# A change to a kernel

A Trainium2 kernel in raw Bass. Each change is traced through the code before it is run; then its result is given, and at the end why.

## The inputs

From the reference program:

~~~python
D_MODEL = 1024
BATCH = 1
SEQ = 256
DEPTH = 1
D_MIX = D_MODEL
HEAD_DIM = 64
RET_WIDTH = D_MIX // 2
SB_WIDTH = D_MIX - RET_WIDTH
N_RET_HEADS = RET_WIDTH // HEAD_DIM
N_SB_HEADS = SB_WIDTH // HEAD_DIM
RET_CHUNK = 128
SB_BLOCK = 128
ROPE_BASE = 10000.0
IN_COLS = 4 * RET_WIDTH + 3 * SB_WIDTH
N_KEYS = 128
N_EXPERTS = N_KEYS * N_KEYS
PEER_HEADS = 8
PEER_TOPK = 16
PEER_QDIM = 256
PEER_HALF = PEER_QDIM // 2
PEER_BLOCK = 128
EPS = 1e-6
N_ATTN_HEADS = 8
N_KV_GROUPS = 2
HEADS_PER_GROUP = N_ATTN_HEADS // N_KV_GROUPS
ATTN_WIDTH = N_ATTN_HEADS * HEAD_DIM
CONV_WIDTH = D_MODEL - ATTN_WIDTH
KV_WIDTH = N_KV_GROUPS * HEAD_DIM
N_BRANCH = 3
CMP_BLOCK = 32
CMP_STRIDE = 16
CMP_HIDDEN = 4 * HEAD_DIM
SEL_BLOCK = 64
SEL_TOPK = 16
WINDOW = 512
Q_BLOCK = 128
CONV_K = 3
D_FF = 4 * D_MODEL
IN_WIDTH = ATTN_WIDTH + 6 * KV_WIDTH + N_BRANCH * N_ATTN_HEADS + 3 * CONV_WIDTH
NEG = -1e30
FORCE_BONUS = 1e4
_drawn_inputs = setup_inputs
def setup_inputs(seed=0):
    out = dict(first_inputs(seed))
    for name, value in second_inputs(seed + 1).items():
        if name != "x":
            out[name + "_2"] = value
    return out
def setup_inputs(seed=0):
    import zlib
    import numpy as np
    out = dict(_drawn_inputs(seed))
    spreads = {}
    factors = {'g_mix_norm_2': 3.368,
     'g_q_2': 8.0,
     'g_k_2': 8.0,
     'b_cmp1_2': 8.0,
     'b_cmp2_2': 38.911,
     'g_out_2': 4.856,
     'g_ffn_norm_2': 4.425}
    for name, (base, spread) in spreads.items():
        noise = np.random.default_rng([zlib.crc32(name.encode()), seed]).standard_normal(out[name].shape)
        drawn = base * np.exp(spread * noise) if base else spread * noise
        out[name] = __import__('jax').numpy.asarray(drawn.astype(out[name].dtype))
    for name, factor in factors.items():
        out[name] = (out[name] * factor).astype(out[name].dtype)
    return out
~~~

## The kernel

This version passes the check below. Parts that the changes do not touch are left out, as marked.

~~~python
from contextlib import ExitStack
import numpy as np
import concourse.bass as bass
from concourse import mybir
ALU = mybir.AluOpType
ACT = mybir.ActivationFunctionType
AX = mybir.AxisListType
F32 = mybir.dt.float32
F32R = mybir.dt.float32r
U32 = mybir.dt.uint32
I32 = mybir.dt.int32
P = 128
NB = 2
T = NB * P
D = 1024
KC = D // P
HD = 64
NH = 8
HW = NH * HD
CHUNK = 512
SLOT = KC * CHUNK
PARTS = 4
PART = SLOT // PARTS
RING = 2
# ... lines 25 to 27 left out
NKEY = 128
NE = NKEY * NKEY
EF = CHUNK // NKEY
# ... lines 31 to 43 left out
DFF = 4096
# ... lines 45 to 54 left out
def constants():
    i = np.arange(P)
    parts = {
# ... lines 58 to 74 left out
    parts["freq"] = np.tile(np.float32(10000.0) ** (-np.arange(half, dtype=np.float32) / np.float32(half)), (P, 1))
    parts["iota"] = np.tile(np.arange(NKEY), (P, 1))
    at, out = 0, []
# ... lines 78 to 92 left out
R_Q, R_K, R_V, R_G, S_Q, S_K, S_V = range(7)
WIN = (S_Q, S_K, R_Q, R_K, S_V, R_V, R_G)
ADA_FIRST = 4
ADA_SECOND = (6, 7, 8, 9)
ADA_GATE1 = (4, 5)
ADA_GATE2 = (10, 11)
ADA = ADA_SECOND + ADA_GATE1 + ADA_GATE2
GROUPS = CHUNK // P
M_SHIFT, M_SCALE, M_SHIFT2, M_SCALE2 = 0, KC, 3 * KC, 4 * KC
G_1, G_2, G_MIX, G_OUT, G_FFN = range(5)
STREAM = (
# ... lines 104 to 111 left out
NTH = {(k, j): n for n, (k, j, _) in enumerate(STREAM)}
def emptied():
    found, count, place = {}, {"act": 0, "dve": 0}, 0
# ... lines 115 to 125 left out
EMPTIED = emptied()
# ... lines 127 to 129 left out
        self.eng, self.sem, self.n = eng, sem, 0
# ... lines 131 to 137 left out
def two_blocks(nc, a, out, stop=None):
    ctx = ExitStack()
    with ctx:
        def sb(name, shape, dt=F32):
            return ctx.enter_context(nc.sbuf_tensor(name, shape, dt))
        def sem(name):
            return ctx.enter_context(nc.semaphore(name))
# ... lines 145 to 150 left out
        pages = sb("pages", [P, 4 * D])
# ... lines 152 to 154 left out
        modc = sb("modc", [P, 5 * KC])
# ... lines 156 to 161 left out
        adab = sb("adab", [P, 6 * KC])
# ... lines 163 to 165 left out
        st = sb("st", [P, 10, 16])
# ... lines 167 to 186 left out
        ps = ctx.enter_context(nc.psum_tensor("ps", [P, 8, 512], F32))
# ... lines 188 to 195 left out
        proj = arena[:, 0:NB * 3584].rearrange("p (b n) -> p b n", b=NB)
        qT = arena[:, 7168:8192].rearrange("p (c t) -> p c t", c=4)
        kT = arena[:, 8192:9216].rearrange("p (c t) -> p c t", c=4)
        tiles = arena[:, 9216:15360].rearrange("p (k n) -> p k n", k=4)
        ada_places = [pages[:, :], arena[:, 0:4096], arena[:, 4096:8192], arena[:, 8192:12288]]
        trig = arena[:, 15360:15488].rearrange("p (f b n) -> p f b n", f=2, b=NB)
        ang = late[:, 512:576].rearrange("p (b n) -> p b n", b=NB)
        turns = late[:, 576:704].rearrange("p (f b n) -> p f b n", f=2, b=NB)
# ... lines 204 to 219 left out
        acts = [v.rearrange("p (f t) -> p f t", f=EF) for v in
# ... lines 221 to 257 left out
        pcT = spare[:, 1024:1536].rearrange("p (b g t) -> p b g t", b=NB, g=NG)
        pcs = spare[:, 1536:1792].rearrange("p (c n) -> p c n", n=CSTEP)
        cst = spare[:, 1792:1840].rearrange("p (k c) -> p k c", k=3)
        uT = arena[:, 4096:6144].rearrange("p (s f t) -> p s f t", s=2, f=4)
        ld_ident, ld_const, ld_x, ld_pos, ld_c, ld_gain, ld_early, ld_keys, ld_gates, ld_late, ld_cmp = (
# ... lines 263 to 268 stand in the diff
        split_lo = sem("split_lo")
        split_lo_pool = sem("split_lo_pool")
# ... lines 271 to 277 stand in the diff
        late_free ksum zrms zstd kv_ready kv_copied blk_ready hdn hdn_out kcmp kvar kstd kcn_ready vcmp_out kct_copied
        s_done s_max p_ready p_masked p_sum pt_done pt_out o_done o_out cs_done c_max c_exp c_ready c_tr c_out co_done co_out
        u_ready u_shifted conv_out fvar fstd relu_done u2_ready fin x_out stored choose0 choose1""".split()
        S = {n: sem(n) for n in names}
        gates_stored = [sem(f"gates_stored{k}") for k in range(2)]
        gates_landed = [sem(f"gates_landed{k}") for k in range(2)]
        block = ctx.enter_context(nc.Block())
# ... lines 285 to 294 stand in the diff
        sum_place.update({j: spare[:, D + n * CHUNK:D + (n + 1) * CHUNK] for n, j in enumerate(ADA_GATE2)})
        def summed(j):
            return list(sum_place).index(j) + 1
        def stands(eng, kind, j):
            n = NTH[kind, j]
            if kind in RAW:
                eng.wait_ge(w_used, RAW_BEFORE[n + 1])
            else:
                eng.wait_ge(parts_used, SPLIT_BEFORE[n + 1])
        def slot_left(eng, n):
            if STREAM[n][0] in RAW:
                eng.wait_ge(w_used, RAW_BEFORE[n + 1])
            elif n in BY_POOL:
                eng.wait_ge(split_lo_pool, SPLIT_BEFORE[n + 1] - POOL0)
            else:
                eng.wait_ge(split_lo, rests(SPLIT_BEFORE[n + 1]))
# ... lines 311 to 314 left out
        def part_of(kind, raw, u, cols=CHUNK):
# ... lines 316 to 319 left out
        def split_part(kind, v, u, cols=CHUNK):
# ... lines 321 to 353 left out
        @block.sync
        def _(sp):
            sp.dma_start(csilu[:, 0, :], a["c"]).then_inc(ld_c, 16)
            sp.dma_start(adab[:, :], a["ada_b"]).then_inc(ld_c, 16)
            sp.dma_start(adab_rows[:, :], a["ada_b_rows"]).then_inc(ld_c, 16)
# ... lines 359 to 375 stand in the diff
                if n >= RING:
                    slot_left(sp, n - RING)
                cols = slice(j * CHUNK, (j + 1) * CHUNK)
                if kind == "dn":
                    src, dst = a["peer_down"][j * P:(j + 1) * P, :], slot
                elif kind == "cmp":
                    src = a["w_cmp1"][j].rearrange("(m p) n -> p m n", p=P)
                    dst = slot.rearrange("p (m n) -> p m n", n=CF)
                elif kind == "down":
                    src = a["w_down"][cols, :].rearrange("(f p) n -> p f n", p=P)
                    dst = slot.rearrange("p (f n) -> p f n", n=D)
                else:
                    w = a[{"win": "w_in", "wout": "w_out", "wq": "w_query", "win2": "w_in2",
                           "wo": "w_o", "up": "w_up"}[kind]]
                    last = min((j + 1) * CHUNK, w.shape[1])
                    src = w[:, j * CHUNK:last].rearrange("(k p) n -> p k n", p=P)
# ... lines 392 to 398 stand in the diff
            sp.dma_start(const[:, hi:], a["const"][:, hi:]).then_inc(ld_const, 16)
            sp.dma_start(posi[:, :], a["positions"].rearrange("(b p) -> p b", p=P),
                         allow_slow_non_contiguous=True).then_inc(ld_pos, 16)
            sp.dma_start(spare[:, :], a["decay"]).then_inc(ld_early, 16)
            sp.dma_start(rgain, a["ret_gain"].partition_broadcast(P)).then_inc(ld_early, 16)
            for k, name in enumerate(("sb_q", "sb_k", "sb_out", "g_q")):
                sp.dma_start(small[:, k, :], a[name].partition_broadcast(P)).then_inc(ld_early, 16)
            sp.dma_start(small[:, 4:7, :].rearrange("p k d -> p (k d)"),
                         a["g_k"].partition_broadcast(P)).then_inc(ld_early, 16)
            sp.dma_start(peT[:, :, :], a["pe"]).then_inc(ld_cmp, 16)
# ... lines 409 to 421 stand in the diff
                weights(n)
            def expert_slots(i, k):
                down, up = slot_parts(i)
                if has_down(i):
                    par, _ = ring_turn(i, 0)
                    if isinstance(i, int):
                        slot_left(sp, NTH["dn", i + LEAD] - RING)
                    elif k == 0:
                        slot_left(sp, down_next - RING)
                        sp.wait_ge(split_lo, rests(down - PARTS))
                    else:
                        sp.wait_ge(split_lo, rests(down - PARTS))
# ... lines 434 to 438 left out
                sp.wait_ge(split_lo, rests(up - PARTS))
# ... lines 440 to 446 left out
            sp.wait_ge(S["late_free"], 1)
            sp.dma_start(late[:, 0:3 * HW], a["conv_w"].partition_broadcast(P)).then_inc(ld_late, 16)
            for n in range(first_late + RING, len(STREAM)):
                weights(n)
            for b in range(NB):
                sp.wait_ge(S["x_out"], b + 1)
                sp.dma_start(out[b * P:(b + 1) * P, :], x_tok[:, b, :]).then_inc(S["stored"], 16)
            sp.wait_ge(S["stored"], 16 * NB)
        @block.tensor
        def _(pe):
            def slot(n, inner):
                pe.wait_ge(w_in_slot[n % RING], 16 * (n // RING + 1))
# ... lines 459 to 476 stand in the diff
            def ada_bias(j, bank):
                pe.matmul(ps[:, bank, :], ident[0:12, j:j + 1].to_broadcast([12, P]), adab_rows[:, :],
                          start=False, stop=True).then_inc(S["ada_used"], 1)
            def ada_gate1(j, bank):
                w = ada_landed(pe, j)
                for k in range(KC):
                    pe.matmul(ps[:, bank, :], csilu[:, 1, k:k + 1].to_broadcast([P, P]), w[:, k, :],
                              start=(k == 0), stop=False)
                ada_bias(j, bank)
            def ada_gate2(j, bank):
                pe.wait_ge(S["ada_summed"], summed(j))
# ... lines 488 to 513 left out
            def row_part(u, first, last):
                hi, lo = (v[:, u, :].rearrange("p (s n) -> p s n", n=512) for v in (w_hi, w_lo))
                for b in range(NB):
                    t = slice(b * P, (b + 1) * P)
                    for half in range(2):
                        o = ps[:, 4 + 2 * b + half, :]
                        pe.matmul(o, a_hi[:, u, t], hi[:, half, :], start=first, stop=False, skip_group_check=True)
# ... lines 521 to 530 stand in the diff
                    token_part(kind, u, bank, width(kind, j))
            def by_columns(kind, j):
                n = NTH[kind, j]
                bank = free_banks(n)
                for u in range(PARTS):
                    split_landed(n, u)
                    column_part(bank, u)
            def turn_round(src, what):
# ... lines 539 to 542 left out
                mm.then_inc(S["tr_done"], 1)
            def turn_h(count, src, scale=lambda b, k: b):
                for b in range(NB):
                    pe.wait_ge(S["h_ready"], count - 1 + b)
                    for k in range(KC):
                        at = 4 * 512 + k * T + b * P
                        mm = pe.matmul(psf[:, at:at + P], src(b, k), diag[:, scale(b, k), :], start=True, stop=True)
                        if b == 1 and k % 4 == 3:
                            mm.then_inc(S["h_turned"], 1)
            def turn_x(count):
                turn_h(count, lambda b, k: x_tok[:, b, k * P:(k + 1) * P])
            def h_stands(rounds, half):
                pe.wait_ge(S["h_split"], 2 * rounds - 1 + half)
            def copied(r):
                pe.wait_ge(S["tr_copied_act"], r)
                pe.wait_ge(S["tr_copied_dve"], r)
            def head_scores(bank, b4):
                for n, (jb, ib) in enumerate(PAIRS):
                    for c in range(4):
                        lo = HD * b4
                        mm = pe.matmul(ps[:, bank + n, c * P:(c + 1) * P], kT[lo:lo + HD, c, jb * P:(jb + 1) * P],
                                       qT[lo:lo + HD, c, ib * P:(ib + 1) * P], start=True, stop=True)
                return mm
            def head_values(bank, tile, v, b4):
                for hh in range(4):
                    col = (2 * hh + b4) * HD
                    w = [tile[:, n * 512 + hh * P:n * 512 + (hh + 1) * P] for n in range(3)]
                    pe.matmul(ps[:, bank, hh * HD:(hh + 1) * HD], w[0], v[:, 0, col:col + HD], start=True, stop=True)
                    at = 4 * HD + hh * HD
                    pe.matmul(ps[:, bank, at:at + HD], w[1], v[:, 0, col:col + HD], start=True, stop=False)
                    mm = pe.matmul(ps[:, bank, at:at + HD], w[2], v[:, 1, col:col + HD], start=False, stop=True)
                return mm
            def log_stays(b4):
                ls = tiles[:, 2 * b4 + 1, :].rearrange("p (k n) -> p k n", k=3)
                pe.wait_ge(S["sb_ls"], b4 + 1)
                pe.matmul(ps[:, 4, :], con("after"), ls[:, 0, :], start=True, stop=True)
                pe.matmul(ps[:, 5, :], con("after"), ls[:, 1, :], start=True, stop=False)
                pe.matmul(ps[:, 5, :], ones, ls[:, 2, :], start=False, stop=True)
                pe.matmul(ps[:, 6, :], con("after"), ls[:, 2, :], start=True, stop=True).then_inc(S["sb_cum"], 1)
# ... lines 582 to 630 stand in the diff
                        mm = pe.transpose(psf[:, at:at + P], proj[:, b, k * P:(k + 1) * P], ident)
                mm.then_inc(S["h_turned"], 1)
            h_stands(2, 1)
            by_tokens("wout", 0)
            pe.wait_ge(S["gate_out"], 1)
            by_tokens("wout", 1)
# ... lines 637 to 639 left out
            def key_scores(j):
                pe.wait_ge(emptied_by["act"], emptied_count("wq", j))
# ... lines 642 to 650 left out
            for j in range(1, 4):
# ... lines 652 to 655 left out
                if j == 2:
                    pe.wait_ge(S["gate_out"], 2)
# ... lines 658 to 668 left out
            with pe.Fori(0, T // (2 * OB * OT)) as turn:
                for q in range(2 * OB):
                    pe.wait_ge(S["onehot_ready"], turn * (2 * OB) + (q + 1))
                    if q % 2 == 0:
                        pe.wait_ge(S["spread_out"], turn * OB + (q // 2 + 1))
# ... lines 674 to 682 left out
            def expert_products(i, k):
                down, up = slot_parts(i)
                if has_down(i):
                    pe.wait_ge(emptied_by["act"], i + (out_next - 2))
# ... lines 687 to 689 left out
                for u in range(PARTS):
                    pe.wait_ge(S["a_lo_ready"], i * PARTS + (u + 1))
# ... lines 692 to 730 left out
            def weigh(i):
                br, pt, bank = i // 2, ptile[:, i % 2, :], bank_set(i)
# ... lines 733 to 806 left out
            last = DFF // CHUNK - 1
            for j in range(last + 2):
                if j <= last:
                    by_columns("up", j)
                if j >= 1:
                    for u in range(PARTS):
                        pe.wait_ge(S["a_lo_ready"], (STEPS + j - 1) * PARTS + u + 1)
# ... lines 814 to 816 left out
        def _(act):
            own = Chain(act, act_own)
            def squares(b0, width, view, row):
                for b in range(NB):
                    act.activation(view(b)[1], view(b)[0], ACT.Square,
                                   accum_out=st[:, row, b0 + b:b0 + b + 1]).then_inc(S["sumsq"], 1)
            def add_squares(j, wait, count, junk):
                act.wait_ge(S[wait], count)
                cols = slice(j * CHUNK, (j + 1) * CHUNK)
                for b in range(NB):
                    act.activation(junk[:, b, 0:CHUNK], x_tok[:, b, cols], ACT.Square,
                                   accum_out=st[:, 0, NB * j + b:NB * j + b + 1]).then_inc(S["sumsq"], 1)
            def root(cols, src, dst, wait, count, done):
                act.wait_ge(S[wait], count)
                rows = (cols + 15) // 16
# ... lines 832 to 841 stand in the diff
                        act.copy(a_hi[:, u, :], acts[:, u, :]).then_inc(S["a_hi_ready"], 1)
                    if SPLIT_BEFORE[n]:
                        act.wait_ge(parts_used, SPLIT_BEFORE[n] + u + 1 - PARTS)
                    act.copy(split_part(kind, w_hi, u, width(kind, j)),
                             part_of(kind, wring[:, n % RING, :], u, width(kind, j))).then_inc(split_hi, 1)
            def h_round(r, order=(0, 1), gain=None, full=0):
                for n, half in enumerate(order):
                    cols = slice(half * 4, half * 4 + 4)
                    if full:
                        act.wait_ge(S["h_scaled"], full - 1 + n)
                        ins = act.copy(hT_hi[:, cols, :], h_full[:, cols, :])
                    else:
                        act.wait_ge(S["h_turned"], 2 * r - 1 + n)
# ... lines 855 to 862 left out
            def copy_round(r, dst):
                act.wait_ge(S["tr_done"], r)
                act.copy(dst, psf[:, 4 * 512:6 * 512]).then_inc(S["tr_copied_act"], 1)
            def empty(kind, j, dst, src, func=ACT.Copy, bias=0.0):
                stands(act, kind, j)
                act.activation(dst, src, func, bias=bias).then_inc(emptied_by["act"], 1)
            act.wait_ge(ld_c, 48)
            act.activation(csilu[:, 1, :], csilu[:, 0, :], ACT.Silu).then_inc(S["silu_c"], 1)
            act.wait_ge(ld_x, 16)
            squares(0, D, lambda b: (x_tok[:, b, :], h_tok[:, b, :]), 0)
            root(NB, 1, 2, "var", 1, "std")
# ... lines 874 to 880 stand in the diff
                own(act.activation(t, psf[:, 4 * 512:7 * 512], ACT.Abs))
                own(act.activation(t, t, ACT.Exp, scale=-1.0))
                act.activation(t, t, ACT.Ln, bias=1.0).then_inc(S["sb_L"], 1)
            def weight_exp(b4):
                t = tiles[:, 2 * b4, :]
                act.wait_ge(S["sb_logw"], b4 + 1)
# ... lines 887 to 889 left out
            act.wait_ge(S["angles"], 1)
            act.activation(trig[:, :, :, :], turns, ACT.Sin).then_inc(S["trig_ready"], 1)
# ... lines 892 to 896 left out
            copy_round(1, qT.rearrange("p c t -> p (c t)"))
            log_break(0)
            split("win", S_V)
            take_win(R_K)
            weight_exp(0)
            log_break(1)
# ... lines 903 to 912 stand in the diff
            act.activation(proj[:, :, 3 * HW:4 * HW], proj[:, :, 3 * HW:4 * HW], ACT.Silu).then_inc(S["ret_gate"], 1)
            act.wait_ge(S["ada_used"], ADA_FIRST + ADA.index(ADA_GATE1[-1]) + 1)
            act.copy(GATE1, psf[:, 0:D]).then_inc(S["gate_out"], 1)
            root(16, 4, 6, "var_s", 3, "std_s")
            h_round(2, (1, 0))
            split("wout", 1)
# ... lines 919 to 924 left out
            def take_scores(j):
                bank = 4 + 2 * (j % 2)
# ... lines 927 to 929 left out
            for j in range(4):
                split(*(("wq", j + 1) if j < 3 else ("dn", 0)))
                b0 = pair("wq", j)
                empty("wq", j, qryT[:, 4 * j:4 * j + 4, :].rearrange("p c t -> p (c t)"),
                      psf[:, b0 * 512:b0 * 512 + 1024])
                if j == 1:
                    act.wait_ge(S["ada_used"], ADA_FIRST + len(ADA))
                    act.copy(GATE2, psf[:, 6 * 512:6 * 512 + D]).then_inc(S["gate_out"], 1)
                if j >= 1:
                    take_scores(j - 1)
            def down_gelu(k):
                b0 = 2 * ((EMPTIED[down0][0] + k) % 2)
                act.activation(acts[k % LEAD].rearrange("p f t -> p (f t)"), psf[:, b0 * 512:b0 * 512 + 1024],
                               ACT.Gelu).then_inc(emptied_by["act"], 1)
# ... lines 944 to 963 left out
            with act.Fori(0, T // (4 * TT)) as turn:
                for q in range(4):
                    group, e, u = turn * 4 + q, q % 2, q // 2
                    if e == 0:
                        act.wait_ge(gates_stored[u], turn * 16 + 16)
                    act.wait_ge(S["onehot_used"], turn * 8 + (OB + 2 * q + 2))
# ... lines 970 to 976 left out
            def expert_split(i, k, up, parts, last_up=None):
                par, landed = ring_turn(i, up)
                act.wait_ge(w_in_slot[par], landed)
                for u in range(PARTS):
                    if last_up is not None:
                        act.wait_ge(parts_used, last_up + (u + 1))
                        act.copy(a_hi[:, u, :], acts[k][:, u, :]).then_inc(S["a_hi_ready"], 1)
                    act.wait_ge(parts_used, parts + (u + 1 - PARTS))
# ... lines 985 to 1008 left out
            def take_win2(j):
                b0, n = pair("win2", j), width("win2", j)
# ... lines 1011 to 1064 left out
            act.copy(kcmpT[:, :], ps[:, 7, 256:320]).then_inc(S["kct_copied"], 1)
# ... lines 1066 to 1072 left out
            act.copy(pcT.rearrange("p b g t -> p (b g t)"), ps[:, 4, :]).then_inc(S["c_out"], 1)
            act.wait_ge(S["conv_out"], 1)
            act.wait_ge(S["o_out"], 5)
            for b in range(NB):
                act.activation(tmp[:, b, :], h_tok[:, b, 0:HW], ACT.Square, accum_out=st[:, 0, b:b + 1])
                act.activation(sh1[:, b, :], z[:, b, Z_H:Z_H + HW], ACT.Square, accum_out=st[:, 0, 2 + b:3 + b])\
                    .then_inc(S["sumsq"], 1)
# ... lines 1080 to 1089 left out
            for j in range(DFF // CHUNK + 1):
# ... lines 1091 to 1095 left out
                if j < DFF // CHUNK:
                    b0 = pair("up", j)
                    if j >= 2:
                        act.wait_ge(S["a_lo_ready"], (STEPS + j - 1) * PARTS)
                    empty("up", j, uT[:, j % 2, :, :].rearrange("p f t -> p (f t)"),
                          psf[:, b0 * 512:b0 * 512 + 1024], ACT.Relu)
# ... lines 1102 to 1107 stand in the diff
                src = proj[:, b, 0:2 * HW].rearrange("p (h f d) -> p h f d", f=2, d=HD // 2)
                dst = h_tok[:, b, :].rearrange("p (h f d) -> p h f d", f=2, d=HD // 2)
                sin, cos = (trig[:, f, b, :].unsqueeze(1).to_broadcast([P, 2 * NH, HD // 2]) for f in range(2))
                own(pool.tensor_tensor(dst[:, :, 0, :], src[:, :, 0, :], cos, ALU.mult))
                own(pool.tensor_tensor(rot[0], src[:, :, 1, :], sin, ALU.mult))
                own(pool.tensor_tensor(dst[:, :, 0, :], dst[:, :, 0, :], rot[0], ALU.subtract))
# ... lines 1114 to 1119 stand in the diff
                    hi, lo = (split_part(STREAM[n][0], v, u) for v in (w_hi, w_lo))
                    pool.tensor_tensor(lo, part_of(STREAM[n][0], wring[:, n % RING, :], u), hi, ALU.subtract)\
                        .then_inc(split_lo_pool, 1)
            with pool.Fori(0, T // (2 * OB * OT)) as turn:
                for q in range(2 * OB):
                    e = q % OB
                    pool.wait_ge(S["onehot_raw"], turn * (2 * OB) + (q + 1))
# ... lines 1127 to 1133 left out
            pool.wait_ge(S["h_turned"], 8)
            own(pool.memset(sh1[0:1, 0, :], 0.0))
            own(pool.memset(sh2[0:2, 0, :], 0.0))
            pool.wait_ge(emptied_by["act"], emptied_count("win2", 4))
            u = z[:, :, Z_H:Z_H + HW]
            pool.tensor_tensor(u, z[:, :, Z_C:Z_C + HW], u, ALU.mult).then_inc(S["u_ready"], 1)
# ... lines 1140 to 1145 left out
            pool.wait_ge(emptied_by["act"], emptied_count("win2", 5))
# ... lines 1147 to 1153 left out
            pool.tensor_tensor(u, u, z[:, :, Z_B:Z_B + HW], ALU.mult).then_inc(S["conv_out"], 1)
        @block.vector
        def _(dve):
            own = Chain(dve, dve_own)
            def rstd(turn, n, width):
                dve.tensor_scalar(st[:, 1, 0:n], st[:, 0, 0:n], 1.0 / width, EPS, ALU.mult, ALU.add)\
                    .then_inc(S["var"], 1)
                dve.wait_ge(S["std"], turn)
                own(dve.reciprocal(st[:, 3, 0:n], st[:, 2, 0:n]))
            def copy_round(r, dst):
                dve.wait_ge(S["tr_done"], r)
                dve.tensor_copy(dst, psf[:, 6 * 512:8 * 512]).then_inc(S["tr_copied_dve"], 1)
            def split(kind, j, acts=None, step=None, parts=range(PARTS)):
                n = NTH[kind, j]
                for u in parts:
                    if acts is not None:
                        act_rest(acts, u, step)
                    dve.wait_ge(split_hi, SPLIT_BEFORE[n] + u + 1)
                    hi, lo = (split_part(kind, v, u, width(kind, j)) for v in (w_hi, w_lo))
                    dve.tensor_tensor(lo, part_of(kind, wring[:, n % RING, :], u, width(kind, j)), hi, ALU.subtract)\
                        .then_inc(split_lo, 1)
            def h_round(r, order=(0, 1), gain=None, shift=None):
                if shift is not None:
                    for half in range(2):
                        dve.wait_ge(S["h_turned"], 2 * r - 1 + half)
# ... lines 1179 to 1181 left out
                        ins.then_inc(S["h_scaled"], 1)
                for n, half in enumerate(order):
                    cols = slice(half * 4, half * 4 + 4)
# ... lines 1185 to 1195 left out
                    ins.then_inc(S["h_split"], 1)
            def over_heads(row, n=NH):
                v = st[:, row, 0:NB * n].rearrange("p (b h) -> p b h", b=NB)
                return v.unsqueeze(3).to_broadcast([P, NB, n, HD])
            def head_gain(k, n=NH):
                return small[:, k, :].unsqueeze(1).unsqueeze(1).to_broadcast([P, NB, n, HD])
# ... lines 1202 to 1204 left out
            def scales(turn, n, width, sums, halves=False):
                dve.wait_ge(S["sumsq"], sums)
                if halves:
                    own(dve.tensor_tensor(st[:, 0, 0:n], st[:, 0, 0:n], st[:, 0, n:2 * n], ALU.add))
                rstd(turn, n, width)
                for b in range(NB):
                    for k in range(b, n, NB):
                        ins = dve.tensor_scalar(diag[:, k, :], ident, st[:, 3, k:k + 1], None, ALU.mult)
# ... lines 1213 to 1222 stand in the diff
                dve.wait_ge(S["mod_ready"], turn)
            def sum_rows(j):
                if j in ADA_SECOND[1:]:
                    dve.wait_ge(S["ada_used"], ADA_FIRST + ADA_SECOND.index(j))
                w, s = ada_landed(dve, j), csilu[:, 1, :]
                own(dve.tensor_scalar(w[:, 0, :], w[:, 0, :], s[:, 0:1], None, ALU.mult))
                for k in range(1, KC):
                    ins = dve.scalar_tensor_tensor(w[:, 0, :] if k < KC - 1 else sum_place[j], w[:, k, :], s[:, k:k + 1],
                                                   w[:, 0, :], ALU.mult, ALU.add)
                    if k < KC - 1:
                        own(ins)
                ins.then_inc(S["ada_summed"], 1)
            dve.wait_ge(S["silu_c"], 1)
            for j in range(ADA_FIRST):
# ... lines 1237 to 1243 stand in the diff
            dve.wait_ge(ld_const, 16)
            own(dve.tensor_copy(posf[:, :], posi[:, :]))
            for b in range(NB):
                own(dve.tensor_scalar(ang[:, b, :], con("freq"), posf[:, b:b + 1], None, ALU.mult))
            for f, quarter in enumerate((0.0, 0.25)):
                t = turns[:, f, :, :]
# ... lines 1250 to 1260 left out
            ins.then_inc(S["angles"], 1)
            def sb_norms():
                dve.wait_ge(S["std_s"], 1)
                own(dve.reciprocal(st[:, 8:10, :], st[:, 6:8, :]))
                for k, v in enumerate((sq_, sk_)):
                    own(dve.tensor_tensor(v, v, over_heads(8 + k), ALU.mult))
                    dve.tensor_tensor(v, v, head_gain(k), ALU.mult).then_inc(S["sbq_ready"], 1)
            def sb_logs(b4):
                t = [tiles[:, 2 * b4 + k, :] for k in range(2)]
                zed = psf[:, 4 * 512:7 * 512]
                dve.wait_ge(S["sb_L"], b4 + 1)
# ... lines 1272 to 1278 left out
            def sb_weights(b4):
                t = tiles[:, 2 * b4, :]
                dve.wait_ge(S["sb_cum"], b4 + 1)
                dve.tensor_tensor(t, t, psf[:, 4 * 512:7 * 512], ALU.add).then_inc(S["sb_logw"], 1)
            def sb_mask(b4):
                t = tiles[:, 2 * b4, :]
                mask = con("before").unsqueeze(1).to_broadcast([P, 4, P])
                dve.wait_ge(S["sb_exp"], b4 + 1)
# ... lines 1287 to 1293 left out
            dve.wait_ge(emptied_by["act"], emptied_count("win", S_Q))
# ... lines 1295 to 1300 left out
            dve.wait_ge(emptied_by["act"], emptied_count("win", S_K))
            head_sums(5, sk_, flat)
            dve.tensor_scalar(st[:, 4:6, :], st[:, 4:6, :], 1.0 / HD, EPS, ALU.mult, ALU.add).then_inc(S["var_s"], 1)
# ... lines 1304 to 1308 left out
            split("win", S_V)
            sb_weights(0)
            sb_mask(0)
            sum_rows(8)
            sb_logs(1)
# ... lines 1314 to 1321 stand in the diff
            for b4 in range(2):
# ... lines 1323 to 1360 stand in the diff
            dve.wait_ge(S["ret_gate"], 1)
            yw = proj[:, :, 0:HW]
            own(dve.tensor_tensor(yw, yw, rgain.unsqueeze(1).to_broadcast([P, NB, HW]), ALU.mult))
            dve.tensor_tensor(yw, yw, proj[:, :, 3 * HW:4 * HW], ALU.mult).then_inc(S["y_ready"], 1)
            h_round(2, (1, 0))
            split("wout", 1)
            dve.wait_ge(S["gate_out"], 1)
            for j in range(2):
# ... lines 1369 to 1371 left out
                b0, cols = pair("wout", j), slice(j * CHUNK, (j + 1) * CHUNK)
# ... lines 1373 to 1377 left out
                dve.sem_inc(emptied_by["dve"], 1)
# ... lines 1379 to 1405 left out
            with dve.Fori(0, PH // 2) as turn:
                dve.wait_ge(S["sub_out"], turn + 1)
# ... lines 1408 to 1525 left out
            for v in range(2):
                for hi in range(2):
                    win = kvA[:, v, :, :].rearrange("p g (n m two) -> p two m g n", two=2, m=8)
# ... lines 1529 to 1646 left out
            for j in range(2):
                if j == 1:
                    split("up", 0, parts=range(PARTS - 1))
                b0, cols = pair("wo", j), slice(j * CHUNK, (j + 1) * CHUNK)
# ... lines 1651 to 1719 left out
~~~

## The check

Each version is built for the chip and then run in the instruction-level simulator with its race detector on. The run must end, and the outputs must be finite and agree with the reference within bounds. A version can fail by a data race, a semaphore race, a deadlock, NaN or inf, wrong values, a read of memory that it has not written, or a refusal by the build. The simulator fills memory that was never written with NaN and refuses most reads of bytes that still belong to an earlier tile.

## Change 1, to the kernel above

~~~diff
--- before.py
+++ after.py
@@ -263,6 +263,7 @@
             sem(s) for s in ("ld_ident", "ld_const", "ld_x", "ld_pos", "ld_c", "ld_gain", "ld_early", "ld_keys", "ld_gates",
                              "ld_late", "ld_cmp"))
         ada_in = [sem(f"ada_in{k}") for k in range(ADA_FIRST)]
+        ada_later_in = sem("ada_later_in")
         w_in_slot = [sem(f"w_in_slot{k}") for k in range(RING)]
         w_used = sem("w_used")
         split_hi = sem("split_hi")
@@ -271,7 +272,7 @@
         parts_used = sem("parts_used")
         emptied_by = {"act": sem("emptied_by_act"), "dve": sem("emptied_by_dve")}
         dve_own, act_own, pool_own = sem("dve_own"), sem("act_own"), sem("pool_own")
-        names = """silu_c h_scaled ada_summed ada_used mod_ready gate_out sumsq var std h_ready h_turned h_split tr_done tr_copied_act tr_copied_dve angles trig_ready
+        names = """silu_c h_scaled ada_summed ada_used mod_taken mod_ready gate_out sumsq var std h_ready h_turned h_split tr_done tr_copied_act tr_copied_dve angles trig_ready
         rot_ready ret_scores ret_decayed ret_y ret_y_out ret_gate var_s std_s sbq_ready sb_z sb_abs sb_exp sb_L sb_ls sb_cum
         sb_logw sb_w sb_y sb_y_out y_ready x1_ready qry_ready sub_done sub_out
         tr_hi a_hi_ready a_lo_ready score_max exp_done sel_ready sel_turned cur_ready onehot_raw onehot_ready onehot_used spread_out weighed x2_ready
@@ -285,10 +286,15 @@
         def emptied_count(kind, j):
             return EMPTIED[NTH[kind, j]][2]
         def pair(kind, j):
-            return 0 if kind == "win" else 2 * (EMPTIED[NTH[kind, j]][0] % 2)
+            return 2 * (EMPTIED[NTH[kind, j]][0] % 2)
+        def ada_rows(j):
+            return a["ada_w"][:, j * CHUNK:(j + 1) * CHUNK].rearrange("(k p) n -> p k n", p=P)
         def ada_landed(eng, j):
             first = j < ADA_FIRST
-            eng.wait_ge(ada_in[j if first else 0], 16 if first else 16 * (ADA.index(j) + 2))
+            if first:
+                eng.wait_ge(ada_in[j], 16)
+            else:
+                eng.wait_ge(ada_later_in, 16 * (ADA.index(j) + 1))
             return ada_places[j if first else 0].rearrange("p (k n) -> p k n", n=CHUNK)
         sum_place = {j: ada_places[j][:, 0:CHUNK] for j in range(ADA_FIRST)}
         sum_place.update({j: ada_sum for j in ADA_SECOND})
@@ -359,17 +365,6 @@
             hi = CONST["ones"][1]
             sp.dma_start(const[:, 0:hi], a["const"][:, 0:hi]).then_inc(ld_ident, 16)
             sp.dma_start(x_tok[:, :, :], a["x"].rearrange("(b p) n -> p b n", p=P)).then_inc(ld_x, 16)
-            def ada_weights(j):
-                first = j < ADA_FIRST
-                if not first:
-                    n = ADA.index(j)
-                    if n and ADA[n - 1] in sum_place:
-                        sp.wait_ge(S["ada_summed"], summed(ADA[n - 1]))
-                    else:
-                        sp.wait_ge(S["ada_used"], ADA_FIRST + n if n else 1)
-                sp.dma_start(ada_places[j if first else 0].rearrange("p (k n) -> p k n", k=KC),
-                             a["ada_w"][:, j * CHUNK:(j + 1) * CHUNK].rearrange("(k p) n -> p k n", p=P))\
-                    .then_inc(ada_in[j if first else 0], 16)
             def weights(n):
                 kind, j, _ = STREAM[n]
                 slot = wring[:, n % RING, :]
@@ -392,7 +387,7 @@
                     dst = slot.rearrange("p (k n) -> p k n", k=KC)[:, :, 0:last - j * CHUNK]
                 sp.dma_start(dst, src).then_inc(w_in_slot[n % RING], 16)
             for j in range(ADA_FIRST):
-                ada_weights(j)
+                sp.dma_start(ada_places[j].rearrange("p (k n) -> p k n", k=KC), ada_rows(j)).then_inc(ada_in[j], 16)
             sp.dma_start(gains[:, :, :], a["gains"]).then_inc(ld_gain, 16)
             for n in range(RING):
                 weights(n)
@@ -409,13 +404,8 @@
             sp.dma_start(cbias[:, :, :], a["b_cmp1"]).then_inc(ld_cmp, 16)
             sp.dma_start(w2[:, :, :, :], a["w_cmp2"].rearrange("v (f p) d -> p v f d", p=P)).then_inc(ld_cmp, 16)
             sp.dma_start(b2[:, :, :], a["b_cmp2"]).then_inc(ld_cmp, 16)
-            turns = {RING + n: j for n, j in enumerate(ADA[0:5])}
-            turns.update({NTH["wout", 1] + 1: 5, NTH["wq", 0] + 1: 10, NTH["wq", 1] + 1: 11})
-            for n in range(RING, NTH["wq", RING] + 1):
-                if n in turns:
-                    ada_weights(turns[n])
-                if n < NTH["wq", RING]:
-                    weights(n)
+            for n in range(RING, NTH["wq", RING]):
+                weights(n)
             sp.wait_ge(S["h_ready"], 4)
             sp.dma_start(keys.rearrange("p c n -> p (c n)"), a["keys"]).then_inc(ld_keys, 16)
             for n in range(NTH["wq", RING], down_next):
@@ -459,18 +449,14 @@
                 return wring[:, n % RING, :].rearrange("p (k n) -> p k n", n=inner)
             def free_banks(n):
                 place = EMPTIED[n][0]
-                if STREAM[n][0] == "win":
-                    if place:
-                        pe.wait_ge(emptied_by["act"], place)
-                    return 0
                 if place >= 2:
                     who, count = BY_PLACE[place - 2]
                     pe.wait_ge(emptied_by[who], count)
                 return 2 * (place % 2)
-            def ada_columns(j):
+            def ada_columns(j, bank):
                 pe.wait_ge(S["ada_summed"], summed(j))
                 for g in range(GROUPS):
-                    at = 3 * 512 + GROUPS * j + g
+                    at = bank * 512 + GROUPS * j + g
                     mm = pe.matmul(psf[:, at:at + 1], sum_place[j][:, g * P:(g + 1) * P], ones[:, 0:1],
                                    start=True, stop=True)
                 mm.then_inc(S["ada_used"], 1)
@@ -521,10 +507,10 @@
                         pe.matmul(o, a_hi[:, u, t], lo[:, half, :], start=False, stop=False, skip_group_check=True)
                         mm = pe.matmul(o, a_lo[:, u, t], hi[:, half, :], start=False, stop=last, skip_group_check=True)
                 mm.then_inc(parts_used, 1)
-            def by_tokens(kind, j, rounds=None):
+            def by_tokens(kind, j, rounds=None, parts=range(PARTS)):
                 n = NTH[kind, j]
                 bank = free_banks(n)
-                for u in range(PARTS):
+                for u in parts:
                     if rounds and u % 2 == 0:
                         h_stands(rounds, u // 2)
                     split_landed(n, u)
@@ -582,49 +568,54 @@
             pe.wait_ge(ld_ident, 16)
             turn_x(2)
             for j in range(ADA_FIRST):
-                ada_columns(j)
+                ada_columns(j, 3)
             by_tokens("win", S_Q, 1)
             by_tokens("win", S_K)
             by_tokens("win", R_Q)
             pe.wait_ge(S["sbq_ready"], 2)
             turn_round(lambda k, b: proj[:, b, (4 * HW + k * P):(4 * HW + (k + 1) * P)], KC)
-            ada_columns(6)
             copied(1)
+            ada_columns(6, 7)
             head_scores(4, 0).then_inc(S["sb_z"], 1)
             by_tokens("win", R_K)
             pe.wait_ge(ld_const, 16)
             log_stays(0)
-            ada_columns(7)
+            ada_columns(7, 7)
             pe.wait_ge(S["sb_logw"], 1)
             head_scores(4, 1).then_inc(S["sb_z"], 1)
             by_tokens("win", S_V)
             log_stays(1)
-            ada_columns(8)
-            by_tokens("win", R_V)
+            ada_columns(8, 7)
+            by_tokens("win", R_V, parts=range(0, 2))
+            pe.wait_ge(emptied_by["act"], emptied_count("win", S_V))
             for b4 in range(2):
                 pe.wait_ge(S["sb_w"], b4 + 1)
-                head_values((7, 2)[b4], tiles[:, 2 * b4, :], proj[:, :, 6 * HW:7 * HW], b4).then_inc(S["sb_y"], 1)
+                head_values(b4, tiles[:, 2 * b4, :], proj[:, :, 6 * HW:7 * HW], b4).then_inc(S["sb_y"], 1)
             pe.wait_ge(S["rot_ready"], 2)
             pe.wait_ge(S["sb_logw"], 2)
-            pe.wait_ge(S["sb_y_out"], 2)
+            pe.wait_ge(S["mod_taken"], 1)
             turn_round(lambda k, b: h_tok[:, b, k * P:(k + 1) * P], KC)
-            by_tokens("win", R_G)
+            by_tokens("win", R_V, parts=range(2, PARTS))
             copied(2)
             head_scores(4, 0).then_inc(S["ret_scores"], 1)
-            ada_columns(9)
+            pe.wait_ge(S["sb_y_out"], 2)
+            by_tokens("win", R_G, parts=range(0, 2))
+            pe.wait_ge(S["ret_decayed"], 1)
+            head_scores(4, 1).then_inc(S["ret_scores"], 1)
+            by_tokens("win", R_G, parts=range(2, PARTS))
+            ada_columns(9, 7)
+            pe.wait_ge(emptied_by["act"], emptied_count("win", R_V))
+            for b4 in range(2):
+                pe.wait_ge(S["ret_decayed"], b4 + 1)
+                head_values(2 + b4, tiles[:, b4, :], proj[:, :, 2 * HW:3 * HW], b4).then_inc(S["ret_y"], 1)
             pe.wait_ge(ld_c, 48)
             pe.wait_ge(emptied_by["act"], emptied_count("win", R_G))
             ada_gate1(4, 0)
-            pe.wait_ge(S["ret_decayed"], 1)
-            head_scores(4, 1).then_inc(S["ret_scores"], 1)
-            head_values(7, tiles[:, 0, :], proj[:, :, 2 * HW:3 * HW], 0).then_inc(S["ret_y"], 1)
-            pe.wait_ge(S["ret_decayed"], 2)
-            head_values(2, tiles[:, 1, :], proj[:, :, 2 * HW:3 * HW], 1).then_inc(S["ret_y"], 1)
             ada_gate1(5, 1)
             for half in (1, 0):
                 pe.wait_ge(S["y_ready"], 2 - half)
                 if half == 1:
-                    pe.wait_ge(S["ret_y_out"], 2)
+                    pe.wait_ge(S["mod_ready"], 2)
                 for k in range(4 * half, 4 * half + 4):
                     for b in range(NB):
                         at = 4 * 512 + k * T + b * P
@@ -832,10 +823,10 @@
                 cols = min(cols, 16)
                 act.activation(st[:, dst:dst + rows, 0:cols], st[:, src:src + rows, 0:cols], ACT.Sqrt)\
                     .then_inc(S[done], 1)
-            def split(kind, j, acts=None, last=None):
+            def split(kind, j, acts=None, last=None, parts=range(PARTS)):
                 n = NTH[kind, j]
                 act.wait_ge(w_in_slot[n % RING], 16 * (n // RING + 1))
-                for u in range(PARTS):
+                for u in parts:
                     if acts is not None:
                         if last is not None:
                             act.wait_ge(parts_used, SPLIT_BEFORE[last] + u + 1)
@@ -874,7 +865,8 @@
             h_round(1, full=2)
             split("win", S_Q)
             def take_win(j):
-                empty("win", j, proj[:, :, j * HW:(j + 1) * HW], ps[:, 0:2, :])
+                b0 = pair("win", j)
+                empty("win", j, proj[:, :, j * HW:(j + 1) * HW], ps[:, b0:b0 + 2, :])
             def log_break(b4):
                 t = tiles[:, 2 * b4, :]
                 act.wait_ge(S["sb_z"], b4 + 1)
@@ -903,10 +895,11 @@
             split("win", R_V)
             take_win(S_V)
             weight_exp(1)
-            split("win", R_G)
+            split("win", R_G, parts=range(0, 2))
+            copy_round(2, qT.rearrange("p c t -> p (c t)"))
+            split("win", R_G, parts=range(2, PARTS))
             take_win(R_V)
             root(16, 5, 7, "var_s", 2, "std_s")
-            copy_round(2, qT.rearrange("p c t -> p (c t)"))
             split("wout", 0)
             take_win(R_G)
             act.wait_ge(emptied_by["act"], emptied_count("win", R_G))
@@ -1102,6 +1095,15 @@
         @block.gpsimd
         def _(pool):
             own = Chain(pool, pool_own)
+            def ada_weights(j):
+                n = ADA.index(j)
+                if n and ADA[n - 1] in sum_place:
+                    pool.wait_ge(S["ada_summed"], summed(ADA[n - 1]))
+                else:
+                    pool.wait_ge(S["ada_used"], ADA_FIRST + n if n else 1)
+                pool.dma_start(pages[:, :].rearrange("p (k n) -> p k n", k=KC), ada_rows(j)).then_inc(ada_later_in, 16)
+            for j in ADA[0:3]:
+                ada_weights(j)
             pool.wait_ge(S["trig_ready"], 1)
             pool.wait_ge(emptied_by["act"], emptied_count("win", R_K))
             for b in range(NB):
@@ -1114,6 +1116,8 @@
                 own(pool.tensor_tensor(dst[:, :, 1, :], src[:, :, 1, :], cos, ALU.mult))
                 own(pool.tensor_tensor(rot[1], src[:, :, 0, :], sin, ALU.mult))
                 pool.tensor_tensor(dst[:, :, 1, :], dst[:, :, 1, :], rot[1], ALU.add).then_inc(S["rot_ready"], 1)
+            for j in ADA[3:]:
+                ada_weights(j)
             for n in BY_POOL:
                 for u in range(PARTS):
                     pool.wait_ge(split_hi, SPLIT_BEFORE[n] + u + 1)
@@ -1213,10 +1217,11 @@
                     ins.then_inc(S["h_ready"], 1)
             dve.wait_ge(ld_ident, 16)
             scales(1, NB, D, 2)
-            def modulation(turn, used, first, scale, which):
-                cols = slice(first, first + 2 * KC)
+            def take_columns(slots, used, bank):
+                cols = slice(GROUPS * slots[0], GROUPS * (slots[-1] + 1))
                 dve.wait_ge(S["ada_used"], used)
-                own(dve.tensor_tensor(modc[:, cols], ps[:, 3, cols], adab[:, cols], ALU.add))
+                return dve.tensor_tensor(modc[:, cols], ps[:, bank, cols], adab[:, cols], ALU.add)
+            def modulation(turn, scale, which):
                 cols = slice(scale, scale + KC)
                 dve.scalar_tensor_tensor(modc[:, cols], modc[:, cols], 1.0, gains[:, which, :], ALU.add, ALU.mult)\
                     .then_inc(S["mod_ready"], 1)
@@ -1237,7 +1242,8 @@
                 sum_rows(j)
             dve.wait_ge(ld_c, 48)
             dve.wait_ge(ld_gain, 16)
-            modulation(1, ADA_FIRST, M_SHIFT, M_SCALE, G_1)
+            own(take_columns(range(ADA_FIRST), ADA_FIRST, 3))
+            modulation(1, M_SCALE, G_1)
             h_round(1, gain=column(modc, M_SCALE), shift=column(modc, M_SHIFT))
             split("win", S_Q)
             dve.wait_ge(ld_pos, 16)
@@ -1314,8 +1320,9 @@
             split("win", R_V)
             sb_weights(1)
             sb_mask(1)
+            take_columns(ADA_SECOND[0:3], ADA_FIRST + 3, 7).then_inc(S["mod_taken"], 1)
             sum_rows(9)
-            split("win", R_G)
+            split("win", R_G, parts=range(0, 2))
             ys, yr = heads(proj[:, :, HW:2 * HW]), heads(proj[:, :, 0:HW])
             sqr = tiles[:, 3, 0:1024].rearrange("p (b h d) -> p b h d", b=NB, d=HD)
             dve.wait_ge(S["rot_ready"], 2)
@@ -1323,38 +1330,43 @@
                 dve.wait_ge(S["sb_y"], b4 + 1)
                 for b in range(NB):
                     ins = dve.tensor_copy(every_other(proj[:, b, HW:2 * HW], b4),
-                                          ps[:, (7, 2)[b4], b * 256:(b + 1) * 256].rearrange("p (h d) -> p h d", d=HD))
+                                          ps[:, b4, b * 256:(b + 1) * 256].rearrange("p (h d) -> p h d", d=HD))
                 ins.then_inc(S["sb_y_out"], 1)
+            copy_round(2, kT.rearrange("p c t -> p (c t)"))
+            split("win", R_G, parts=range(2, PARTS))
             dve.wait_ge(S["sb_y_out"], 2)
             head_sums(5, ys, sqr)
             dve.tensor_scalar(st[:, 5, :], st[:, 5, :], 1.0 / HD, EPS, ALU.mult, ALU.add).then_inc(S["var_s"], 1)
-            copy_round(2, kT.rearrange("p c t -> p (c t)"))
-            dve.wait_ge(S["std_s"], 2)
-            own(dve.reciprocal(st[:, 9, :], st[:, 7, :]))
-            own(dve.tensor_tensor(ys, ys, over_heads(9), ALU.mult))
-            dve.tensor_tensor(ys, ys, head_gain(2), ALU.mult).then_inc(S["y_ready"], 1)
-            split("wout", 0)
-            for b4 in range(2):
+            def ret_decay(b4):
                 dve.wait_ge(S["ret_scores"], b4 + 1)
                 for n in range(3):
                     ins = dve.tensor_tensor(tiles[:, b4, n * 512:(n + 1) * 512].rearrange("p (h i) -> p h i", h=4),
                                             ps[:, 4 + n, :].rearrange("p (h i) -> p h i", h=4),
                                             decay[:, n % 2, b4::2, :], ALU.mult)
                 ins.then_inc(S["ret_decayed"], 1)
+            ret_decay(0)
+            dve.wait_ge(S["std_s"], 2)
+            own(dve.reciprocal(st[:, 9, :], st[:, 7, :]))
+            own(dve.tensor_tensor(ys, ys, over_heads(9), ALU.mult))
+            dve.tensor_tensor(ys, ys, head_gain(2), ALU.mult).then_inc(S["y_ready"], 1)
+            split("wout", 0, parts=range(0, 2))
+            ret_decay(1)
+            split("wout", 0, parts=range(2, PARTS))
             for b4 in range(2):
                 dve.wait_ge(S["ret_y"], b4 + 1)
                 for b in range(NB):
                     ins = dve.tensor_copy(every_other(proj[:, b, 0:HW], b4),
-                                          ps[:, (7, 2)[b4], b * 256:(b + 1) * 256].rearrange("p (h d) -> p h d", d=HD))
+                                          ps[:, 2 + b4, b * 256:(b + 1) * 256].rearrange("p (h d) -> p h d", d=HD))
                 ins.then_inc(S["ret_y_out"], 1)
             dve.wait_ge(S["ret_y_out"], 2)
             ysum = st[:, 4, :].rearrange("p (b h) -> p b h", b=NB)
             own(dve.tensor_reduce(ysum, yr, AX.X, ALU.add))
             own(dve.tensor_scalar(st[:, 4, :], st[:, 4, :], 1.0 / HD, None, ALU.mult))
             own(dve.tensor_tensor(yr, yr, over_heads(4), ALU.subtract))
-            modulation(2, ADA_FIRST + len(ADA_SECOND), M_SHIFT2, M_SCALE2, G_2)
             head_sums(4, yr, sqr)
             dve.tensor_scalar(st[:, 4, :], st[:, 4, :], 1.0 / HD, EPS, ALU.mult, ALU.add).then_inc(S["var_s"], 1)
+            own(take_columns(ADA_SECOND[3:], ADA_FIRST + len(ADA_SECOND), 7))
+            modulation(2, M_SCALE2, G_2)
             dve.wait_ge(S["std_s"], 3)
             own(dve.reciprocal(st[:, 8, :], st[:, 6, :]))
             own(dve.tensor_tensor(yr, yr, over_heads(8), ALU.mult))
~~~

### Trace

1. The hunks, in order.
- New DMA semaphore `ada_later_in` and new name `mod_taken`.
- `pair` and `free_banks` now rotate `win` over banks 0,1 / 2,3. `ada_landed` uses `ada_later_in` for slots 4 to 11.
- Later `ada_weights` leaves the sync queue for gpsimd (`pages`). `keys` follows the plain weight loop.
- `ada_columns` takes a bank: 3 for slots 0 to 3, 7 for 6 to 9.
- `by_tokens` and ACT's `split` take `parts`.
- PE order is rebuilt: R_V and R_G are halved, `head_values` goes to banks 0,1 and then 2,3, and PE waits on `mod_taken` and `mod_ready` 2.
- ACT moves `copy_round(2)` between the halves of `split("win", R_G)`. `take_win` reads the rotated pair.
- DVE: `take_columns` leaves `modulation`; `ret_decay` is interleaved with `split("wout", 0)`.

2. Bank places. The WIN order S_Q, S_K, R_Q, R_K, S_V, R_V, R_G has places 0 to 6, so first banks 0, 2, 0, 2, 0, 2, 0. The next tile, `wout` 0, has place 7 and bank 2. For place 4, `BY_PLACE[2]` names the drain of R_Q, the previous user of banks 0,1. The body of `emptied()` is left out; all win drains are ACT's, in order, through `take_win`.

3. Does S_K (banks 2,3, no wait at place 1) overwrite modulation columns 0 to 15 in bank 3 before DVE reads them? PE first runs S_Q with `h_stands(1, ...)`. `h_split` comes from `h_round(1, ...)`, which DVE runs after `own(take_columns(range(ADA_FIRST), ADA_FIRST, 3))`. The read is complete first.

4. Bank 7. `ada_columns(6, 7)` now follows `copied(1)`, so DVE's round 1 copy of banks 6,7 has ended. Slots 6, 7, 8 write columns 24 to 35; `log_stays` and `head_scores` stay in banks 4 to 6. `take_columns(ADA_SECOND[0:3], 7, 7)` waits for `ada_used` 7, which is 4+3, and reads 24:36. PE's next write of bank 7 is `turn_round` 2, behind `mod_taken` 1. Slot 9 writes 36 to 39 after `copied(2)`; DVE waits for 8 and reads 36:40. PE's next write of bank 7, the y transposes, waits for `mod_ready` 2, which follows that read. No bank 7 access is unordered.

5. Does `modulation(2)` read modc 32:36, written by the first take, without its own wait? An awaited `own` instruction sits later on DVE. The Trainium skill says VectorE's queue is strict FIFO, that a held semaphore wait or an intervening op removes the stale read, and here many awaited ones intervene. This closes.

6. Banks 0,1: S_V drains, PE waits `emptied_count("win", S_V)`, and `head_values(0/1)` writes. DVE copies `ps[:, b4, ...]` and raises `sb_y_out`. PE waits for `sb_y_out` 2 before R_G, and for R_G's drain before `ada_gate1(4, 0)`. Banks 2,3: R_V waits for R_K's drain and stays half summed while PE works elsewhere. `first_mm` clears bits only in its own bank, by the Trainium skill's PSUM page, so the open sums in 2,3 survive starts in 0, 1 and 4 to 7. The return values go to 2,3 after R_V's drain. `wout` 0 comes after `h_stands(2, 1)`, hence after `y_ready` 2 and DVE's copies of `ps[:, 2 + b4, ...]`. The removed `ret_y_out` wait is thereby covered.

7. Banks 4 to 6 in the return phase. `turn_round` 2 needs `sb_logw` 2, after DVE's last read of the stick-breaking cumulative sums. `head_scores(4, 0)` needs `copied(2)`; `head_scores(4, 1)` needs `ret_decayed` 1. The y transposes with half 1 hit banks 6,7 after `mod_ready` 2, later on DVE than `ret_decay(1)`.

8. `tiles`. `ret_decay(0)` writes tile 0 and `ret_decay(1)` tile 1; `sqr` uses tile 3. PE read tiles 0 and 2 in `head_values` and 1 and 3 in `log_stays`, all before `sb_y` 2, which DVE awaited. qT and kT are overwritten after `tr_done` 2, behind the old score matmuls on PE.

9. Deadlock through the halves.
- ACT's R_G parts 0,1 need R_V parts 0,1 used; PE does those before any attention value. ACT then waits for `tr_done` 2, PE for `sb_w` 2, `rot_ready` 2 and `mod_taken`. All come from earlier ACT or DVE work and Pool.
- PE then runs R_V 2,3, whose splits preceded. That frees R_G 2,3 on ACT, then DVE's `split("win", R_G, parts=range(2, PARTS))`, `var_s` 2 and `ret_decay(0)`.
- PE meanwhile sits at `ret_decayed` 1, needing none of its own later work.
- `std_s` 2 comes before ACT's `split("wout", 0)`. DVE's `wout` parts 0,1 need R_G 0,1 used, already done. PE then runs R_G 2,3, so ACT finishes `wout` 0, DVE emits `ret_decayed` 2 and the return values follow.
- ACT's GATE1 wait is `ada_used` 10 = 4+5+1, before `root` for `std_s` 3. PE reaches both gates without `std_s` 3, and `mod_ready` 2 is emitted before DVE waits for it. No cycle.

10. Pool loads. Slot 6 waits for `ada_used` 1, the last read of `pages`' first sum. Slots 7 and 8 wait for `ada_summed` 5 and 6. After the rotation, 9 waits for 7; 4 for `ada_summed` 8; 5 for `ada_used` 9; 10 for `ada_used` 10; 11 for `ada_summed` 9. Each earlier consumer awaited its own `ada_later_in` value (16, 32, ..., 128) before that release. So only one DMA is in flight on the semaphore, and each wait is met by one set of increments. The fp32 copy without cast is legal for gpsimd.

11. Can Pool's front loads block rotation? Slot 8's issue needs `sum_rows(7)`, whose line is left out; DVE's first printed wait on rotation is `rot_ready` 2, later than `sum_rows(9)`. Slot 9 needs rotation finished, which behind the front loads needs only `trig_ready` and R_K's drain, both before S_V's values. This closes on the printed lines.

12. Can Pool's tail block? `BY_POOL` splits now stand behind slot 11, hence behind `sum_rows(10)`. The definition of `BY_POOL` and the call for that sum are left out. In the former sync order, slot 11's load stood before the load of `wq` 2, so `sum_rows(10)` cannot depend on `wq` 2 or later. Only a Pool split of `wq` 1 or earlier that the sum depends on would make a cycle, and nothing printed shows one.

13. Does `keys` lose a needed wait, now that the sync queue no longer waits for slot 11's turn? It still waits for `h_ready` 4; its location is left out, and nothing printed places it in `pages` or a sum place.

14. The riskiest new access is the reuse of bank 7 by column sums between two transpose rounds; `pe.wait_ge(S["mod_taken"], 1)` and the `mod_ready` 2 wait close it. The remaining doubt is Pool's tail order in unprinted lines. The forecast is a pass.

Verdict before the run: it passes the check (chance of passing: 81 in 100).

### Result

The version passed the check.

## Why change 1 passed

A near version failed with a data race:

~~~text
PsumBankConflict: PSUM bank conflict (core 0): PE WRITE(ps) and the earlier Activation READ(ps) both use PSUM bank 0, partitions 0-31, and nothing orders them: the earlier instruction is Activation instruction #21 and engine PE is only synchronized with Activation instructions through #17.
Prior Instruction I-6542 : ACT Activation wait:S[parts_used]>=8 out=[dt.float32@arena_set+2560:[[16384, 128], [3584, 2], [1, 512]]] in=[dt.float32@ps_set:[[4096, 128], [1, 1024]], 0, 1, 0] func=ActivationFunctionType.Copy  update:S[emptied_by_act]++1
[cut]
~~~

From that version to this one:

~~~diff
--- before.py
+++ after.py
@@ -575,6 +575,6 @@
             pe.wait_ge(S["sbq_ready"], 2)
             turn_round(lambda k, b: proj[:, b, (4 * HW + k * P):(4 * HW + (k + 1) * P)], KC)
+            copied(1)
             ada_columns(6, 7)
-            copied(1)
             head_scores(4, 0).then_inc(S["sb_z"], 1)
             by_tokens("win", R_K)
@@ -866,5 +866,6 @@
             split("win", S_Q)
             def take_win(j):
-                empty("win", j, proj[:, :, j * HW:(j + 1) * HW], ps[:, 0:2, :])
+                b0 = pair("win", j)
+                empty("win", j, proj[:, :, j * HW:(j + 1) * HW], ps[:, b0:b0 + 2, :])
             def log_break(b4):
                 t = tiles[:, 2 * b4, :]
~~~

The easiest place to break was the new rotation of the `win` banks, because PE and ACT must name the same pair for each tile. `free_banks` ends in `return 2 * (place % 2)`. `take_win` matches it with `b0 = pair("win", j)` and `ps[:, b0:b0 + 2, :]`.

The near version drained `ps[:, 0:2, :]` for every tile. The message's ACT instruction I-6542 writes at `arena_set+2560`, which is 5 * 512, hence S_K. It waits for `parts_used` 8 and reads 1024 columns from the start of `ps`. S_K stands in banks 2 and 3. Banks 0 and 1 are by then free for R_Q, whose `free_banks` wait covers only the S_Q drain. The PE write is likely R_Q's, since the message does not name it.

The rule, from the message and the PSUM page, is that two engines' accesses to one bank and quadrant must be ordered.

The other hunk puts `copied(1)` before `ada_columns(6, 7)`. Without it, `ada_columns(6, 7)` waits only for slot 6's sum, whose `sum_rows(6)` call is left out; if that sum precedes DVE's round 1 copy, PE could write bank 7 while DVE still copies `psf[:, 6 * 512:8 * 512]`. That second conflict was not run separately. The simulator's pass settles nothing about the chip.

The trace in hindsight. The forecast was right. Steps 2 and 4 decide it. Step 2 recounts to banks 0, 2, 0, 2, 0, 2, 0, and step 1 notes that `take_win` follows the pair. Step 4 gives the `copied(1)` order and the counts 7 and 8 for bank 7. The pairing of PE's bank with ACT's read, where the near version failed, is only noted in step 1 and never tested as a question. Step 14 ranks bank 7 between the transpose rounds as riskiest instead. Steps 2, 11, 12 and 13 rested partly on left-out lines: `emptied()`, the `sum_rows(7)` and `sum_rows(10)` calls, `BY_POOL`, and the place of `keys`. The pass settles the doubts about Pool's tail order and the `keys` load as far as the simulator checks them.

To carry over. When a change makes a producer rotate PSUM banks, check that every drain computes the same bank from the same place. When a small write moves into a bank used by a transpose round, check that PE waits for that round's copy first.
